# A change to a kernel

A Trainium2 kernel in raw Bass. Each change is traced through the code before it is run; then its result is given, and at the end why.

## The inputs

From the reference program:

~~~python
D_MODEL = 1024
BATCH = 1
SEQ = 1024
DEPTH = 1
CHUNK = 64
N_META = 16
BLOCK = 128
HEAD_DIM = 64
SWA_WINDOW = 128
SWA_WIN_CHUNKS = SWA_WINDOW // CHUNK
SWA_Q_HEADS = 8
SWA_KV_HEADS = 2
SWA_GROUP = SWA_Q_HEADS // SWA_KV_HEADS
SWA_WIDTH = SWA_Q_HEADS * HEAD_DIM
SWA_KV_WIDTH = SWA_KV_HEADS * HEAD_DIM
FOX_HEADS = 8
FOX_WIDTH = FOX_HEADS * HEAD_DIM
RMS_EPS = 1e-6
ATTN_SCALE = HEAD_DIM ** -0.5
NEG_INF = -1e30
IN_SPLITS = (SWA_WIDTH, SWA_KV_WIDTH, SWA_KV_WIDTH, SWA_WIDTH,
             FOX_WIDTH, FOX_WIDTH, FOX_WIDTH, FOX_WIDTH, FOX_HEADS,
             D_MODEL, D_MODEL)
D_IN = sum(IN_SPLITS)
kernel_name = "hybrid_swa_sink_fox_gated_block"
_drawn_inputs = setup_inputs
def setup_inputs(seed: int = 0) -> dict:
    key = jax.random.key(seed)
    ks = jax.random.split(key, 12)
    f32 = jnp.float32
    x = jax.random.normal(ks[0], (BATCH, SEQ, D_MODEL), f32)
    meta_tokens = jax.random.normal(ks[1], (N_META, D_MODEL), f32)
    g_pre = 1.0 + 0.1 * jax.random.normal(ks[2], (DEPTH, D_MODEL), f32)
    w_in = jax.random.normal(ks[3], (DEPTH, D_MODEL, D_IN), f32) * D_MODEL ** -0.5
    b_forget = 3.0 + 0.5 * jax.random.normal(ks[4], (DEPTH, FOX_HEADS), f32)
    b_gate = 0.1 * jax.random.normal(ks[5], (DEPTH, 2, D_MODEL), f32)
    sinks = 0.5 * jax.random.normal(ks[6], (DEPTH, SWA_KV_HEADS, SWA_GROUP), f32)
    w_up_swa = jax.random.normal(ks[7], (DEPTH, SWA_WIDTH, D_MODEL), f32) * SWA_WIDTH ** -0.5
    w_up_fox = jax.random.normal(ks[8], (DEPTH, FOX_WIDTH, D_MODEL), f32) * FOX_WIDTH ** -0.5
    w_out = jax.random.normal(ks[9], (DEPTH, D_MODEL, D_MODEL), f32) * D_MODEL ** -0.5
    g_post = 1.0 + 0.1 * jax.random.normal(ks[10], (DEPTH, D_MODEL), f32)
    return {"x": x, "meta_tokens": meta_tokens, "g_pre": g_pre, "w_in": w_in,
            "b_forget": b_forget, "b_gate": b_gate, "sinks": sinks,
            "w_up_swa": w_up_swa, "w_up_fox": w_up_fox, "w_out": w_out, "g_post": g_post}
def setup_inputs(seed=0):
    import zlib
    import numpy as np
    out = dict(_drawn_inputs(seed))
    spreads = {}
    factors = {}
    for name, (base, spread) in spreads.items():
        noise = np.random.default_rng([zlib.crc32(name.encode()), seed]).standard_normal(out[name].shape)
        drawn = base * np.exp(spread * noise) if base else spread * noise
        out[name] = __import__('jax').numpy.asarray(drawn.astype(out[name].dtype))
    for name, factor in factors.items():
        out[name] = (out[name] * factor).astype(out[name].dtype)
    return out
~~~

## The kernel

This version passes the check below. Parts that the changes do not touch are left out, as marked.

~~~python
from contextlib import ExitStack
import numpy as np
import concourse.bass as bass
from concourse import mybir
F32 = mybir.dt.float32
F32R = mybir.dt.float32r
BF16 = mybir.dt.bfloat16
ALU = mybir.AluOpType
ACT = mybir.ActivationFunctionType
P = 128
D_MODEL = 1024
SEQ = 1024
N_META = 16
LENGTH = SEQ + N_META
HEAD = 64
HEADS = 8
CHUNK = 64
KT = D_MODEL // P
NQ = SEQ // P
BANK = 512
EPS = 1e-6
SCALE = HEAD ** -0.5
MASK = -1e30
BIG = 3e38
PAIRS = 4
W_SWA = N_META + CHUNK + P
W_SLOTS = 8
F_LOW = 32
A_ROWS = N_META + CHUNK
COL_QA, COL_KA, COL_VA, COL_ZA = 0, 512, 640, 768
COL_QF, COL_KF, COL_VF, COL_ZF = 1280, 1792, 2304, 2816
COL_FF, COL_GA, COL_GF = 3328, 3336, 4360
ALL_TOKENS = [(0, 352), (352, 352), (704, 336)]
EARLY_TOKENS = [(0, N_META + 2 * P)] + [(N_META + 2 * P * x, 2 * P) for x in range(1, 4)]
REAL_TOKENS = [(N_META + 2 * P * x, 2 * P) for x in range(4)]
OUT_GROUPS = [(0, 4), (4, 2), (6, 2)]
U_RING = 4
EARLY_CHUNKS = 12
FILL = {("s", 11): (2, 1, 1, 1, 1, 1, 2, 2), ("s", 8): (1,) * NQ, ("f", 12): (2, 2, 1, 1, 2, 1, 2, 1), ("f", 8): (1,) * NQ}
POOL_GAINS = (3, 4, 6, 7, 8)
S_RING = 3
T_RING = 2
PT_RING = 3
BOTH = 2
COPY_ENGINE = ("act", "act", "dve", "dve", "act")
class Step:
    def __init__(self, kind, name=None, entry=None, c=None, t0=None, w=None, last=None, n=None, i=None, b=None,
                 d=None, half=None, t=None, k=None):
        self.kind = kind
        self.name = name
        self.entry = entry
        self.c = c
        self.t0 = t0
        self.w = w
        self.last = last
        self.n = n
        self.i = i
        self.b = b
        self.d = d
        self.half = half
        self.t = t
        self.k = k
        self.stage = None
        self.groups = []
        self.pieces = []
        self.first_piece = None
        self.last_piece = None
        self.n_tiles = None
def entries_of():
    out = [("f", 0), ("ks", 0), ("qs", 0), ("vs", 0)]
    for j in range(PAIRS):
        out += [("kf", j), ("qf", j), ("vf", j)]
        out += ([("qs", j + 1)] if j + 1 < PAIRS else []) + [("zs", j)] + ([("zf", j - 1)] if j else [])
    out += [("zf", PAIRS - 1)]
    for d in range(KT):
        out += [("ga", d), ("gf", d), ("up", d)]
    for _ in OUT_GROUPS:
        out += [("out", d) for d in range(KT)]
    return out
def item_of(stage, t):
    if stage[0] == "s":
        tiles = [(0, A_ROWS), (A_ROWS, P)]
        pieces = [(0, W_SWA)]
    else:
        tiles = [(0, N_META)] + [(N_META + P * j, P) for j in range(t + 1)]
        n = t + 1
        k = -(-(N_META + P * n) // BANK)
        per = [n // k + (1 if x < n % k else 0) for x in range(k)]
        per.sort()
        pieces, at = [], 0
        for x, c in enumerate(per):
            w = P * c + (N_META if x == 0 else 0)
            pieces.append((at, w))
            at += w
    return tiles, pieces
def schedule():
    entries = entries_of()
    number = {}
    for e, name in enumerate(entries):
        number.setdefault(name, []).append(e)
    steps = []
# ... lines 102 to 107 left out
        for c, (t0, w) in enumerate(ranges):
# ... lines 109 to 183 left out
    for d in range(KT):
        for b, g in enumerate(("ga", "gf")):
            for c in range(2):
                steps.append(Step("gate", b=b, d=d, c=c, entry=number[(g, d)][0], last=c == 1))
                if d == 0 and b == 0 and c == 0:
                    steps.append(Step("split_y"))
        ups = [[Step("up", b=b, d=d, c=c, entry=number[("up", d)][0], last=b == 1 and c == 1) for b in range(2)]
               for c in range(2)]
        if d < KT - 1:
            steps += ups[0] + ups[1]
        else:
            splits = [[Step("split_m", d=x, c=c, k=KT * c + x) for x in range(KT)] for c in range(2)]
            steps += splits[0][:3] + ups[0] + splits[0][3:] + ups[1]
    for g, (n0, n) in enumerate(OUT_GROUPS):
        for d in range(KT):
            steps.append(Step("out", half=g, d=d, t0=n0 * P, w=n * P, entry=number[("out", d)][g], last=True,
                              k=KT * g + d))
            if g == 0 and d == 0:
                steps += splits[1]
            if g and d % 2 and d // 2 < OUT_GROUPS[g - 1][1]:
                steps += [Step("natural", n=OUT_GROUPS[g - 1][0] + d // 2, half=part) for part in range(2)]
            if g and d % 2 == 0 and 1 <= d // 2 <= OUT_GROUPS[g - 1][1]:
                steps += [Step(kind, n=OUT_GROUPS[g - 1][0] + d // 2 - 1) for kind in ("root", "finish")]
            if g == 2 and d == 0:
                steps += [Step("root", n=3), Step("finish", n=3)]
            if g == len(OUT_GROUPS) - 1 and d == KT - 2:
                steps += [Step("natural", n=x, half=0) for x in range(n0, n0 + n)]
    steps += [Step("natural", n=x, half=1) for x in range(n0, n0 + n)] + [
        Step(kind, n=x) for kind in ("root", "finish") for x in range(n0, n0 + n)]
    timed, seen = [], 5
    for st in steps:
        if st.entry is not None and st.kind != "split_w" and (
                st.entry > 2):
            while seen < len(entries) and seen <= st.entry + (2 if st.kind == "out" else 1):
                timed.append(Step("split_w", entry=seen))
                seen += 1
        timed.append(st)
    steps = timed
    n_piece = n_group = n_pgroup = n_chunk = n_natural = 0
    freed = {"act": 0, "dve": 0}
    for st in steps:
# ... lines 225 to 243 left out
        elif st.kind in ("close", "last_pv", "y_copy"):
# ... lines 245 to 268 left out
    for st in steps:
# ... lines 270 to 274 left out
    for st in steps:
# ... lines 276 to 292 left out
    steps = woven
    return entries, steps, owner, totals
def groups_of(st):
    return st.groups if st.kind in ("values", "open") else []
def build(nc, x, meta_tokens, g_pre, w_in, b_forget, b_gate, sinks, w_up_swa, w_up_fox, w_out, g_post,
          ident_in, const_in, rows_in, out):
    entries, steps, owner, totals = schedule()
    items_done_groups = {}
    for st in steps:
        if st.kind == "open":
            items_done_groups[st.i] = st.groups[-1]
    x_v = x.rearrange("b (n p) d -> (b n) p d", p=P)
# ... lines 305 to 309 left out
    neg_c_dram = nc.dram_tensor("neg_c_dram", (HEADS, LENGTH), F32).ap()
    with ExitStack() as ctx:
        def sb(name, shape, dt=F32, on=ctx):
            return on.enter_context(nc.sbuf_tensor(name, shape, dt))
        def sem(name):
            return ctx.enter_context(nc.semaphore(name))
        PS = ctx.enter_context(nc.psum_tensor("PS", [P, 8, BANK], F32))
        S_BANK, T_BANK, Y_BANK, PJ_BANK = 0, 3, 5, 6
# ... lines 318 to 328 left out
        stat = sb("stat", [P, 10, NQ + 1])
# ... lines 330 to 359 left out
        mrg = ExitStack()
        y_hi = sb("y_hi", [P, 2 * PAIRS, SEQ], F32R, on=mrg)
        y_lo = sb("y_lo", [P, 2 * PAIRS, SEQ], F32R, on=mrg)
        tanh_g = sb("tanh_g", [P, 2, 2, BANK], on=mrg)
        gated = sb("gated", [P, 2, 2, BANK], on=mrg)
        mrg.close()
        fin = ExitStack()
        o_t = sb("o_t", [P, 2, KT, BANK], on=fin)
        g_post_row = sb("g_post_row", [P, D_MODEL], on=fin)
        x_again = sb("x_again", [P, NQ, D_MODEL], on=fin)
        result = sb("result", [P, 2, D_MODEL], on=fin)
        squares2 = sb("squares2", [P, D_MODEL], on=fin)
        fin.close()
        ident_b = const[:, 0:P]
        causal = const[:, P:2 * P]
        alibi = const[:, 2 * P:].rearrange("p (h w) -> p h w", h=HEADS)
        ones_row = rows[0:1, 0:P]
        first_block_row = rows[0:1, P:P + A_ROWS]
        meta_far_row = rows[0:1, P + A_ROWS:].rearrange("o (h n) -> o h n", h=HEADS)
        x_t = [v_a[:, :, :].rearrange("p a b -> p (a b)")] + [y[:, i, :] for i in range(NQ - 1)]
        x_t.append(p_t[:, 0:2, :].rearrange("p a b -> p (a b)"))
# ... lines 381 to 390 left out
        w_raw = [w_raw_slots[:, 0], w_raw_slots[:, 1], w_raw_third[:, :, :], w_raw_fourth[:, :, :]]
        w_low = [w_low_slots[:, 0], w_low_slots[:, 1]] + [x[:, 0, 0:D_MODEL].rearrange("p (k c) -> p k c", k=KT)
                                                          for x in (qq_f, kk_f)]
        w_hi = [w_hi_slots[:, 0], w_hi_slots[:, 1]] + [x[:, 1, 0:D_MODEL].rearrange("p (k c) -> p k c", k=KT)
                                                       for x in (qq_f, kk_f)]
        for x in range(4):
            w_raw.append(y[:, :, 2 * P * x:2 * P * x + P])
            w_low.append(y_r[:, :, 2 * P * x:2 * P * x + P])
            w_hi.append(y_r[:, :, 2 * P * x + P:2 * P * (x + 1)])
        x_loaded = [sem(f"x_loaded{i}") for i in range(NQ + 1)]
        w_loaded = [sem(f"w_loaded{i}") for i in range(W_SLOTS)]
        const_loaded = sem("const_loaded")
        bf_loaded = sem("bf_loaded")
        g_pre_loaded = sem("g_pre_loaded")
        ident_loaded = sem("ident_loaded")
        neg_c_stored = sem("neg_c_stored")
        neg_c_loaded = sem("neg_c_loaded")
        again_loaded = [sem(f"again_loaded{i}") for i in range(NQ)]
        g_post_loaded = sem("g_post_loaded")
        out_stored = [sem(f"out_stored{i}") for i in range(2)]
# ... lines 411 to 454 left out
        out_done = sem("out_done")
        out_copied = sem("out_copied")
        natural_done = sem("natural_done")
        out_squared = sem("out_squared")
        out_var = sem("out_var")
        out_rooted = sem("out_rooted")
        result_scaled = sem("result_scaled")
        result_ready = {"pool": sem("result_ready_pool"), "dve": sem("result_ready_dve")}
        block = ctx.enter_context(nc.Block())
        first_out = len(entries) - KT * len(OUT_GROUPS)
        def slot_of(e):
            if e < 4:
                return e
            if e < first_out:
                return e % 2
            return (first_out % 2, (first_out + 1) % 2, 4, 5, 6, 7)[(e - first_out) % 6]
        def w_parts(e):
            kind, j = entries[e]
            slot = w_raw[slot_of(e)]
            if kind in ("qs", "zs"):
                base = COL_QA if kind == "qs" else COL_ZA
                return [(slot[:, :, g * HEAD:(g + 1) * HEAD],
                         w_v[:, :, base + (j + PAIRS * g) * HEAD:base + (j + PAIRS * g + 1) * HEAD])
                        for g in range(2)]
            if kind == "up":
                cols = slice(j * P, (j + 1) * P)
                return [(slot[g * HEAD:(g + 1) * HEAD, 0:PAIRS, :], wus_v[g][:, :, cols]) for g in range(2)] + [
                    (slot[:, PAIRS:KT, :], wuf_v[:, :, cols])]
            if kind == "f":
                return [(slot[:, :, 0:F_LOW], w_v[:, :, COL_FF:COL_FF + F_LOW])]
            if kind == "out":
                return [(slot, wo_v[:, :, j * P:(j + 1) * P])]
            base = {"ks": COL_KA, "vs": COL_VA, "qf": COL_QF, "kf": COL_KF, "vf": COL_VF, "zf": COL_ZF,
                    "ga": COL_GA, "gf": COL_GF}[kind] + j * P
            return [(slot, w_v[:, :, base:base + P])]
# ... lines 490 to 502 left out
        for st in steps:
# ... lines 504 to 532 left out
        def split_done(e):
            return (w_ready["pool"], e + 1) if e < by_pool else (w_ready["dve"], e - by_pool + 1)
        def groups_now(st):
            return st.groups[:2] if st.kind == "open" else st.n.groups[st.t + 2:st.t + 3]
        def bank4(bank, r):
            return PS[:, bank, :].rearrange("p (k t) -> p k t", k=4)[:, :, 0:r]
        def bank_of(k):
            return PJ_BANK + k % 2 if k >= EARLY_CHUNKS else U_RING + k % 4
        def high_part(st, h):
            part = slice(h * HEAD, (h + 1) * HEAD)
            if st.name[0] == "kf":
                return part, kk_f[part, h, st.t0:st.t0 + st.w]
            return part, (qq_f if st.name[0] == "qf" else qq_s)[part, h, st.t0 - N_META:st.t0 - N_META + st.w]
        def fox_keys_low(j):
            return v_t[:, :].bitcast(F32R) if j else qq_f[:, :, :].rearrange("p a b -> p (a b)")[:, 0:LENGTH]
        def key_places(g, k, half):
            src, dst = k[g * HEAD:(g + 1) * HEAD], kk_s[half * HEAD:(half + 1) * HEAD, g]
            real = src[:, N_META:].rearrange("p (n w) -> p n w", n=NQ)
            meta = src[:, 0:N_META].rearrange("p (o w) -> p o w", o=1).to_broadcast([HEAD, NQ - 1, N_META])
            return [(dst[:, :, A_ROWS:], real), (dst[:, 1:, N_META:A_ROWS], real[:, 0:NQ - 1, CHUNK:]),
                    (dst[:, 0, 0:A_ROWS], src[:, 0:A_ROWS]), (dst[:, 1:, 0:N_META], meta)]
        def store_halves(queue, n, who, before):
            for x in range(2):
                cols = slice(x * BANK, (x + 1) * BANK)
                queue.wait_ge(result_ready[who], before + x + 1)
                queue.dma_start(out_v[n][:, cols], result[:, n % 2, cols]).then_inc(out_stored[n % 2], 16)
        def natural(n):
            return PS[:, 4 + 2 * (n % 2):6 + 2 * (n % 2), :].rearrange("p a b -> p (a b)")
        def values_copies(g, tiles):
            what, n0 = tiles[0]
            bank = PS[:, T_BANK + g % T_RING, :]
            if (what, n0) == ("f", 0):
                return [(v_f[h * HEAD:h * HEAD + N_META, 0, h * HEAD:(h + 1) * HEAD],
                         bank[0:N_META, h * HEAD:(h + 1) * HEAD]) for h in range(2)]
            r = A_ROWS if what == "a" else P
            dst = {"a": v_a, "b": v_b, "f": v_f}[what][0:r, n0:n0 + len(tiles), :]
            return [(dst, bank[0:r, 0:P * len(tiles)].rearrange("p (n d) -> p n d", n=len(tiles)))]
        last_score_of_stage = {}
        for st in steps:
            if st.kind == "piece":
                last_score_of_stage[st.n.stage] = st.n
        CONST_LOADS = 5
        VALUES_COPIES = 3
        KEYS_PLACED = 8
        @block.sync
        def _(sp):
            def load_const(dst, src):
                sp.dma_start(dst, src).then_inc(const_loaded, 16)
            def load_w(e):
                if last_in_slot[e] is not None:
                    sp.wait_ge(*entry_end[last_in_slot[e]])
                elif e >= first_out:
                    sp.wait_ge(m_split, KT if slot_of(e) < 6 else 2 * KT)
                for dst, src in w_parts(e):
                    sp.dma_start(dst, src).then_inc(w_loaded[slot_of(e)], 16)
            def load_x(n):
                if n == 0:
                    sp.dma_start(x_t[0][0:N_META, :], meta_tokens).then_inc(x_loaded[0], 16)
                else:
                    sp.dma_start(x_t[n], x_v[n - 1]).then_inc(x_loaded[n], 16)
            with nc.allow_non_contiguous_dma(reason="small constants"):
                for n in range(3):
                    load_x(n)
                load_w(0)
                for n in range(3, 6):
                    load_x(n)
                sp.dma_start(bf[:, :], b_forget.rearrange("o h -> h o")).then_inc(bf_loaded, 16)
                load_w(1)
                load_x(6)
                load_w(2)
                load_x(7)
                load_x(8)
                load_const(const[:, :], const_in.bitcast(BF16))
                load_const(rows[:, :], rows_in.bitcast(BF16))
                load_const(sink[:, :], sinks.rearrange("o g h -> o (g h)").to_broadcast([P, HEADS]))
                for b in range(2):
                    load_const(half_bg[:, b, :], b_gate[0, b].rearrange("(k p) -> p k", p=P))
                for e in range(3, len(entries)):
                    nth = e - first_out
                    if nth == 4:
                        sp.wait_ge(m_ready, 2 * KT)
                        sp.wait_ge(up_done, 4 * KT)
                        sp.dma_start(g_post_row[:, :], g_post.to_broadcast([P, D_MODEL])).then_inc(g_post_loaded, 16)
                    if 4 <= nth < 4 + NQ:
                        n = nth - 4
                        sp.dma_start(x_again[:, n, :], x_v[n]).then_inc(again_loaded[n], 16)
                    load_w(e)
                    kind, j = entries[e - 2]
                    if kind == "kf":
                        if j == 0:
                            sp.wait_ge(neg_c_ready, 1)
                            sp.dma_start(neg_c_dram, neg_c_rows).then_inc(neg_c_stored, 16)
                            sp.wait_ge(neg_c_stored, 16)
                        else:
                            sp.wait_ge(logits_ready, last_score_of_stage[("f", j - 1)].last_piece[1] + 1)
                        for h in range(2):
                            sp.dma_start(neg_c[:, h, :], neg_c_dram[2 * j + h:2 * j + h + 1, :].to_broadcast(
                                [P, LENGTH])).then_inc(neg_c_loaded, 16)
                store_halves(sp, NQ - 1, "dve", 0)
        @block.gpsimd
        def _(pool):
            def split_lo(e):
                s = slot_of(e)
                pool.wait_ge(w_hi_ready, e + 1)
                if entries[e][0] == "f":
                    cols = slice(0, HEADS)
                    nc.gpsimd.tensor_tensor(w_hi[s][:, :, F_LOW:F_LOW + HEADS], w_raw[s][:, :, cols],
                                            w_hi[s][:, :, cols].bitcast(F32), ALU.subtract).then_inc(w_ready["pool"], 1)
                    return
                nc.gpsimd.tensor_tensor(w_low[s], w_raw[s], w_hi[s].bitcast(F32),
                                        ALU.subtract).then_inc(w_ready["pool"], 1)
            for st in steps:
                if st.kind == "split_w" and st.entry < by_pool:
                    split_lo(st.entry)
                if st.kind == "drain" and st.n.last and st.n.name[0] in ("kf", "qf", "qs"):
                    kind, j = st.n.name
                    pool.wait_ge(low_ready, low_target[(kind, j)])
                    for h in range(2):
                        here, there = slice(h * HEAD, (h + 1) * HEAD), slice((1 - h) * HEAD, (2 - h) * HEAD)
                        if kind == "kf":
                            dst, src = kk_f[there, h, :], fox_keys_low(j)[here, :]
                        else:
                            qq = qq_f if kind == "qf" else qq_s
                            dst, src = qq[there, h, :], qq[here, h, :]
                        pool.dma_start(dst, src).then_inc(stacked[kind], 16)
                if st.kind == "place_keys":
                    g = st.t
                    if g == 0:
                        pool.wait_ge(*drained[swa_keys_chunk])
                    for to, what in key_places(g, k_s_lo, 1 - g):
                        pool.dma_start(to, what).then_inc(stacked["ks"], 16)
                if st.kind == "u_square" and st.n in POOL_GAINS:
                    if st.n == POOL_GAINS[0]:
                        pool.wait_ge(g_pre_loaded, 16)
                    pool.wait_ge(x_squared, st.n + 1)
                    nc.gpsimd.tensor_tensor(x_t[st.n], x_t[st.n], g_pre_row[:, :], ALU.mult).then_inc(x_gained, 1)
                if st.kind == "finish" and st.n < NQ - 1:
                    n = st.n
                    pool.wait_ge(again_loaded[n], 16)
                    for x in range(1 if n < NQ - 2 else 2):
                        cols = slice(0, D_MODEL) if n < NQ - 2 else slice(x * BANK, (x + 1) * BANK)
                        pool.wait_ge(result_scaled, n + x + 1)
                        nc.gpsimd.tensor_tensor(result[:, n % 2, cols], result[:, n % 2, cols],
                                                x_again[:, n, cols], ALU.add).then_inc(result_ready["pool"], 1)
                if st.kind == "up" and st.b == 1:
                    pool.wait_ge(up_gated, 4 * st.d + 2 * st.c + 2)
                    nc.gpsimd.tensor_tensor(y[:, st.d, st.c * BANK:(st.c + 1) * BANK], gated[:, 0, st.c, :],
                                            gated[:, 1, st.c, :], ALU.add).then_inc(m_ready, 1)
        @block.scalar
        def _(act):
            def split_hi(e):
                s = slot_of(e)
                act.wait_ge(w_loaded[s], w_target[e])
                cols = slice(0, F_LOW if entries[e][0] == "f" else P)
                nc.scalar.activation(w_hi[s][:, :, cols], w_raw[s][:, :, cols], ACT.Copy).then_inc(w_hi_ready, 1)
            with nc.allow_non_contiguous_dma(reason="a broadcast row"):
                act.dma_start(g_pre_row, g_pre.to_broadcast([P, D_MODEL])).then_inc(g_pre_loaded, 16)
                act.dma_start(ident[:, :], ident_in).then_inc(ident_loaded, 16)
            def store(n):
                act.wait_ge(result_ready["pool"], n + 1)
                act.dma_start(out_v[n], result[:, n % 2, :]).then_inc(out_stored[n % 2], 16)
            act.wait_ge(cleared, 1)
            nc.scalar.activation(stat[:, 9, 0:1], stat[:, 9, 1:2], ACT.Sqrt).then_inc(x_rooted, 1)
            for st in steps:
                if st.kind == "split_w":
                    split_hi(st.entry)
                elif st.kind == "u_square":
# ... lines 700 to 704 left out
                    nc.scalar.activation(squares[0:r, :], x_t[n][0:r, :], ACT.Square,
                                         accum_out=stat[0:r, 0, n:n + 1]).then_inc(x_squared, 1)
                elif st.kind == "u_var":
                    n = st.n
                    act.wait_ge(var_ready, n + 1)
                    nc.scalar.activation(stat[:, 2, n:n + 1], stat[:, 1, n:n + 1], ACT.Sqrt).then_inc(x_rooted, 1)
                elif st.kind == "u_copy":
                    n = st.n
# ... lines 713 to 724 left out
                elif st.kind == "drain":
# ... lines 726 to 735 left out
                    elif kind == "ks":
                        nc.scalar.activation(k_s_hi[:, st.t0:st.t0 + st.w], src, ACT.Copy).then_inc(swa_keys_high, 1)
                    elif kind in ("kf", "qf", "qs"):
                        if st.name == ("qf", 0) and st.c == 0:
# ... lines 740 to 751 left out
                elif st.kind == "piece":
                    k, st = st.n.first_piece + st.t, st.n
                    b = st.i % 2
                    for h in range(2):
# ... lines 756 to 761 left out
                        nc.scalar.activation(probs_ring[b][:, h, 0:width], probs_ring[b][:, h, 0:width], ACT.Exp, bias=bias,
                                             scale=-1.0, accum_out=den[:, b, h:h + 1]).then_inc(exp_done, 1)
                        if st.stage[0] == "s":
                            hh = st.stage[1] + PAIRS * h
# ... lines 766 to 796 left out
                elif st.kind == "out":
                    act.wait_ge(out_done, st.k + 1)
                    if st.half >= 2:
                        act.wait_ge(natural_done, 2 * OUT_GROUPS[st.half - 1][0])
                    nc.scalar.activation(o_t[:, st.half % 2, st.d, 0:st.w], PS[:, st.k % 4, 0:st.w],
                                         ACT.Copy).then_inc(out_copied, 1)
                elif st.kind == "natural":
                    n, half = st.n, st.half
                    if n == NQ - 2 and half == 0:
                        store(n - 1)
                    act.wait_ge(natural_done, st.k + 1)
                    if st.k:
                        act.wait_ge(out_squared, st.k)
                    nc.scalar.activation(squares2[:, 0:BANK], natural(n)[:, half * BANK:(half + 1) * BANK], ACT.Square,
                                         accum_out=stat[:, (4, 8)[half], n:n + 1]).then_inc(out_squared, 1)
                elif st.kind == "root":
                    n = st.n
                    act.wait_ge(out_var, n + 1)
                    nc.scalar.activation(stat[:, 6, n:n + 1], stat[:, 5, n:n + 1], ACT.Sqrt).then_inc(out_rooted, 1)
                elif st.kind == "finish" and 0 < st.n < NQ - 2:
                    store(st.n - 1)
            store_halves(act, NQ - 2, "pool", NQ - 2)
            act.wait_ge(out_stored[0], 16 * (NQ // 2 + 1))
            act.wait_ge(out_stored[1], 16 * (NQ // 2 + 1))
        @block.vector
        def _(dve):
            chain = [0]
            def link(ins):
                chain[0] += 1
                ins.then_inc(dve_chain, 1)
                dve.wait_ge(dve_chain, chain[0])
            def root(base, n):
                b, h, t = (stat[:, base + x, n:n + 1] for x in (1, 2, 3))
                link(nc.vector.reciprocal(t, h))
                link(nc.vector.scalar_tensor_tensor(out=t, in0=t, scalar=b, in1=h, op0=ALU.mult, op1=ALU.add))
                return nc.vector.reciprocal(t, t)
            def norm(st):
# ... lines 834 to 843 left out
                for h in range(2):
                    nc.vector.tensor_scalar(probs_ring[b][:, h, own], probs_ring[b][:, h, own],
                                            rec[:, b, h:h + 1], None, ALU.mult).then_inc(normed, 1)
            nc.vector.memset(stat[:, :, :], 1.0).then_inc(cleared, 1)
            nc.vector.memset(f_ones, 1.0).then_inc(cleared, 1)
            nc.vector.memset(v_f[:, 0, :], 0.0).then_inc(cleared, 1)
            nc.vector.memset(meta_probs[:, :, :], 0.0).then_inc(cleared, 1)
            for st in steps:
                if st.kind == "split_w" and st.entry >= by_pool:
                    s = slot_of(st.entry)
                    dve.wait_ge(w_hi_ready, st.entry + 1)
                    nc.vector.tensor_tensor(w_low[s], w_raw[s], w_hi[s].bitcast(F32),
                                            ALU.subtract).then_inc(w_ready["dve"], 1)
                elif st.kind == "u_var":
                    n = st.n
                    dve.wait_ge(x_squared, n + 1)
                    nc.vector.tensor_scalar(stat[:, 1, n:n + 1], stat[:, 0, n:n + 1], 0.25 / D_MODEL, 0.25 * EPS,
                                            ALU.mult, ALU.add).then_inc(var_ready, 1)
                elif st.kind == "u_newton":
                    dve.wait_ge(x_rooted, st.n + 2)
                    root(0, st.n).then_inc(x_newton, 1)
                elif st.kind == "u_norm":
# ... lines 866 to 870 left out
                    if n in POOL_GAINS:
                        dve.wait_ge(x_gained, POOL_GAINS.index(n) + 1)
                        nc.vector.tensor_scalar(x_t[n], x_t[n], stat[:, 3, n:n + 1], None,
                                                ALU.mult).then_inc(x_normed, 1)
                        continue
                    nc.vector.scalar_tensor_tensor(out=x_t[n][0:r, :], in0=x_t[n][0:r, :],
                                                   scalar=stat[0:r, 3, n:n + 1], in1=g_pre_row[0:r, :], op0=ALU.mult,
                                                   op1=ALU.mult).then_inc(x_normed, 1)
                elif st.kind == "u_lo":
                    n = st.n
# ... lines 881 to 888 left out
                elif st.kind == "drain":
# ... lines 890 to 893 left out
                    if kind == "f":
# ... lines 895 to 897 left out
                        nc.vector.tensor_tensor(f_x[:, tok], f_x[:, tok], src[F_LOW:F_LOW + HEADS, :],
                                                ALU.add).then_inc(chunk_drained, 1)
                    elif kind == "ks":
                        tok = slice(st.t0, st.t0 + st.w)
# ... lines 902 to 916 left out
                    elif kind in ("vs", "vf"):
                        if kind == "vf" and st.c == 0:
                            dve.wait_ge(stacked["kf"], 32 * (st.name[1] + 1))
                        nc.vector.tensor_copy(v_t[:, st.t0:st.t0 + st.w], src).then_inc(chunk_drained, 1)
                        if kind == "vs" and st.last:
                            dve.wait_ge(*drained[st.k])
# ... lines 923 to 928 left out
                    else:
# ... lines 930 to 937 left out
                        nc.vector.scalar_tensor_tensor(out=yy, in0=zz, scalar=0.5, in1=yy, op0=ALU.mult,
                                                       op1=ALU.mult).then_inc(z_used, 1)
                elif st.kind == "place_keys":
                    for to, what in key_places(st.t, k_s_hi, st.t):
                        dve.wait_ge(*drained[swa_keys_chunk])
                        nc.vector.tensor_copy(to, what.bitcast(F32)).then_inc(swa_keys_placed, 1)
                elif st.kind == "forget" and st.t == 0:
                    dve.wait_ge(const_loaded, 16 * CONST_LOADS)
                    nc.vector.tensor_scalar(half_bg[:, :, :], half_bg[:, :, :], 0.5, None, ALU.mult
                                            ).then_inc(cleared, 1)
                    nc.vector.tensor_scalar(neg_sink[:, :], sink[:, :], -1.0, None, ALU.mult).then_inc(cleared, 1)
                    dve.wait_ge(cleared, 6)
                    dve.wait_ge(*drained[2 * len(EARLY_TOKENS) - 2])
# ... lines 951 to 953 left out
                elif st.kind == "forget":
                    dve.wait_ge(f_back, 2)
                    link(nc.vector.tensor_tensor(f_x, f_x, f_e, ALU.add))
                    nc.vector.tensor_tensor_scan(neg_c_rows, f_ones, f_x, 0.0, ALU.mult,
                                                 ALU.add).then_inc(neg_c_ready, 1)
                elif st.kind == "values":
                    for g, who, v, tiles in st.groups:
# ... lines 961 to 1006 left out
                elif st.kind == "up":
# ... lines 1008 to 1011 left out
                    nc.vector.scalar_tensor_tensor(out=gated[:, st.b, st.c, :], in0=tanh_g[:, st.b, st.c, :],
                                                   scalar=1.0, in1=PS[:, 4 + 2 * st.b + st.c, :], op0=ALU.add,
                                                   op1=ALU.mult).then_inc(up_gated, 1)
                elif st.kind == "split_m":
                    dve.wait_ge(m_hi_ready, st.k + 1)
                    tok = slice(st.c * BANK, (st.c + 1) * BANK)
                    nc.vector.scalar_tensor_tensor(out=m_lo[:, st.d, tok], in0=y[:, st.d, tok], scalar=0.5,
                                                   in1=m_hi[:, st.d, tok].bitcast(F32), op0=ALU.mult,
                                                   op1=ALU.subtract).then_inc(m_split, 1)
                elif st.kind == "natural":
                    n = st.n
                    dve.wait_ge(out_squared, st.k + 1)
                    if st.half == 0:
                        link(nc.vector.tensor_scalar(stat[:, 9, n:n + 1], stat[:, 4, n:n + 1], 0.25 / D_MODEL,
                                                     0.25 * EPS, ALU.mult, ALU.add))
                    else:
                        nc.vector.scalar_tensor_tensor(out=stat[:, 5, n:n + 1], in0=stat[:, 8, n:n + 1],
                                                       scalar=0.25 / D_MODEL, in1=stat[:, 9, n:n + 1], op0=ALU.mult,
                                                       op1=ALU.add).then_inc(out_var, 1)
                elif st.kind == "root":
                    dve.wait_ge(out_rooted, st.n + 1)
                    link(root(4, st.n))
                elif st.kind == "finish":
                    n = st.n
                    if n == 0:
                        dve.wait_ge(g_post_loaded, 16)
                    if n >= 2:
                        dve.wait_ge(out_stored[n % 2], 16 * (n // 2))
                    for x in range(1 if n < NQ - 2 else 2):
                        cols = slice(0, D_MODEL) if n < NQ - 2 else slice(x * BANK, (x + 1) * BANK)
                        nc.vector.scalar_tensor_tensor(out=result[:, n % 2, cols], in0=natural(n)[:, cols],
                                                       scalar=stat[:, 7, n:n + 1], in1=g_post_row[:, cols],
                                                       op0=ALU.mult, op1=ALU.mult).then_inc(result_scaled, 1)
                    if n == NQ - 1:
                        dve.wait_ge(again_loaded[n], 16)
                        for x in range(2):
                            cols = slice(x * BANK, (x + 1) * BANK)
                            dve.wait_ge(result_scaled, n + 2 + x)
                            nc.vector.tensor_tensor(result[:, n % 2, cols], result[:, n % 2, cols],
                                                    x_again[:, n, cols], ALU.add).then_inc(result_ready["dve"], 1)
        @block.tensor
        def _(pe):
            def three(dst, e, k, hi, lo, first, last):
                s = slot_of(e)
                pe.matmul(dst, w_hi[s][:, k, :], hi, start=first, stop=False)
                pe.matmul(dst, w_hi[s][:, k, :], lo, start=False, stop=False)
                return pe.matmul(dst, w_low[s][:, k, :], hi, start=False, stop=last)
            def free_bank_of(g):
                if g >= T_RING:
                    who, v = owner[g - T_RING]
                    pe.wait_ge(group_freed[who], v)
            pe.wait_ge(ident_loaded, 16)
            for st in steps:
                if st.kind in ("project", "gate", "up", "out"):
                    pe.wait_ge(*split_done(st.entry))
                if st.kind == "u_norm":
                    n = st.n
# ... lines 1069 to 1156 left out
                    def transposes(n):
                        g, pg, who, v, tiles = st.groups[n]
                        free_bank_of(g)
                        for j, (h, x_, c0, w) in enumerate(tiles):
                            pe.wait_ge(normed, 2 * st.i + min(h, 1) + 1)
                            src = meta_probs[:, b, :] if h == BOTH else probs_ring[b][:, h, c0:c0 + w]
                            ins = pe.transpose(PS[0:w, T_BANK + g % T_RING, j * P:(j + 1) * P], src, ident[:, :])
                        ins.then_inc(transposed, 1)
# ... lines 1165 to 1212 left out
                elif st.kind == "out":
# ... lines 1214 to 1217 left out
                    if st.k >= 4:
                        pe.wait_ge(out_copied, st.k - 3)
                    tok = slice(st.t0, st.t0 + st.w)
                    for k in range(KT):
                        if st.k == 0:
                            pe.wait_ge(m_split, k + 1)
                        ins = three(PS[:, st.k % 4, 0:st.w], st.entry, k, m_hi[:, k, tok], m_lo[:, k, tok], k == 0,
                                    k == KT - 1)
                    ins.then_inc(out_done, 1)
                elif st.kind == "natural":
                    n = st.n
                    g = sum(1 for n0, _ in OUT_GROUPS if n0 <= n) - 1
                    if st.k == 0:
                        pe.wait_ge(up_gated, 4 * KT)
                    pe.wait_ge(out_copied, KT * g + 4 * (st.half + 1))
                    if n >= 2:
                        pe.wait_ge(result_scaled, n - 1)
                    t = n - OUT_GROUPS[g][0]
                    for d in range(4 * st.half, 4 * st.half + 4):
                        ins = pe.transpose(PS[:, 4 + 2 * (n % 2) + d // 4, (d % 4) * P:(d % 4 + 1) * P],
                                           o_t[:, g % 2, d, t * P:(t + 1) * P], ident[:, :])
                    ins.then_inc(natural_done, 1)
_INS = ["x", "meta_tokens", "g_pre", "w_in", "b_forget", "b_gate", "sinks", "w_up_swa", "w_up_fox", "w_out",
        "g_post"]
def constants():
    def bf16_bits(a):
        return (np.ascontiguousarray(a, np.float32).view(np.uint32) >> 16).astype(np.uint16)
    slopes = 2.0 ** -np.arange(1, HEADS + 1)
# ... lines 1246 to 1259 left out
def kernel(**inputs):
# ... lines 1261 to 1266 left out
    for name, a in data.items():
        arrays[f"in_{name}_dram"] = a
        args.append(nc.dram_tensor(f"in_{name}_dram", a.shape, mybir.dt.from_np(a.dtype), kind="ExternalInput").ap())
    args.append(nc.dram_tensor("out_dram", (1, SEQ, D_MODEL), F32, kind="ExternalOutput").ap())
# ... lines 1271 to 1273 left out
~~~

## The check

Each version is built for the chip and then run in the instruction-level simulator with its race detector on. The run must end, and the outputs must be finite and agree with the reference within bounds. A version can fail by a data race, a semaphore race, a deadlock, NaN or inf, wrong values, a read of memory that it has not written, or a refusal by the build. The simulator fills memory that was never written with NaN and refuses most reads of bytes that still belong to an earlier tile.

## Change 1, to the kernel above

~~~diff
--- before.py
+++ after.py
@@ -24,7 +24,7 @@
 BIG = 3e38
 PAIRS = 4
 W_SWA = N_META + CHUNK + P
-W_SLOTS = 8
+W_SLOTS = 10
 F_LOW = 32
 A_ROWS = N_META + CHUNK
 COL_QA, COL_KA, COL_VA, COL_ZA = 0, 512, 640, 768
@@ -41,6 +41,7 @@
 S_RING = 3
 T_RING = 2
 PT_RING = 3
+AGAIN_RING = 3
 BOTH = 2
 COPY_ENGINE = ("act", "act", "dve", "dve", "act")
 class Step:
@@ -74,8 +75,7 @@
     out += [("zf", PAIRS - 1)]
     for d in range(KT):
         out += [("ga", d), ("gf", d), ("up", d)]
-    for _ in OUT_GROUPS:
-        out += [("out", d) for d in range(KT)]
+    out += [("out", d) for d in range(KT)]
     return out
 def item_of(stage, t):
     if stage[0] == "s":
@@ -194,21 +194,25 @@
         else:
             splits = [[Step("split_m", d=x, c=c, k=KT * c + x) for x in range(KT)] for c in range(2)]
             steps += splits[0][:3] + ups[0] + splits[0][3:] + ups[1]
+    def naturals(n, parts):
+        cuts = (0, 4, KT) if parts == 2 else (0, 4, KT - 1, KT)
+        return [Step("natural", n=n, half=x, t0=cuts[x], w=cuts[x + 1] - cuts[x], last=x == parts - 1)
+                for x in range(parts)]
     for g, (n0, n) in enumerate(OUT_GROUPS):
         for d in range(KT):
-            steps.append(Step("out", half=g, d=d, t0=n0 * P, w=n * P, entry=number[("out", d)][g], last=True,
+            steps.append(Step("out", half=g, d=d, t0=n0 * P, w=n * P, entry=number[("out", d)][0], last=True,
                               k=KT * g + d))
             if g == 0 and d == 0:
                 steps += splits[1]
             if g and d % 2 and d // 2 < OUT_GROUPS[g - 1][1]:
-                steps += [Step("natural", n=OUT_GROUPS[g - 1][0] + d // 2, half=part) for part in range(2)]
+                steps += naturals(OUT_GROUPS[g - 1][0] + d // 2, 2)
             if g and d % 2 == 0 and 1 <= d // 2 <= OUT_GROUPS[g - 1][1]:
                 steps += [Step(kind, n=OUT_GROUPS[g - 1][0] + d // 2 - 1) for kind in ("root", "finish")]
             if g == 2 and d == 0:
                 steps += [Step("root", n=3), Step("finish", n=3)]
-            if g == len(OUT_GROUPS) - 1 and d == KT - 2:
-                steps += [Step("natural", n=x, half=0) for x in range(n0, n0 + n)]
-    steps += [Step("natural", n=x, half=1) for x in range(n0, n0 + n)] + [
+            if g == len(OUT_GROUPS) - 1 and d == KT - 3:
+                steps += [naturals(x, 3)[0] for x in range(n0, n0 + n)]
+    steps += [naturals(x, 3)[part] for part in (1, 2) for x in range(n0, n0 + n)] + [
         Step(kind, n=x) for kind in ("root", "finish") for x in range(n0, n0 + n)]
     timed, seen = [], 5
     for st in steps:
@@ -366,9 +370,14 @@
         fin = ExitStack()
         o_t = sb("o_t", [P, 2, KT, BANK], on=fin)
         g_post_row = sb("g_post_row", [P, D_MODEL], on=fin)
-        x_again = sb("x_again", [P, NQ, D_MODEL], on=fin)
+        x_again = sb("x_again", [P, AGAIN_RING, D_MODEL], on=fin)
         result = sb("result", [P, 2, D_MODEL], on=fin)
-        squares2 = sb("squares2", [P, D_MODEL], on=fin)
+        squares2 = sb("squares2", [P, BANK], on=fin)
+        w_hi_late = sb("w_hi_late", [P, 2, KT, P], F32R, on=fin)
+        late = ExitStack()
+        w_raw_late = sb("w_raw_late", [P, 2, KT, P], on=late)
+        late.close()
+        w_low_late = sb("w_low_late", [P, 2, KT, P], F32R, on=fin)
         fin.close()
         ident_b = const[:, 0:P]
         causal = const[:, P:2 * P]
@@ -397,6 +406,10 @@
             w_raw.append(y[:, :, 2 * P * x:2 * P * x + P])
             w_low.append(y_r[:, :, 2 * P * x:2 * P * x + P])
             w_hi.append(y_r[:, :, 2 * P * x + P:2 * P * (x + 1)])
+        for x in range(2):
+            w_raw.append(w_raw_late[:, x])
+            w_low.append(w_low_late[:, x])
+            w_hi.append(w_hi_late[:, x])
         x_loaded = [sem(f"x_loaded{i}") for i in range(NQ + 1)]
         w_loaded = [sem(f"w_loaded{i}") for i in range(W_SLOTS)]
         const_loaded = sem("const_loaded")
@@ -461,13 +474,13 @@
         result_scaled = sem("result_scaled")
         result_ready = {"pool": sem("result_ready_pool"), "dve": sem("result_ready_dve")}
         block = ctx.enter_context(nc.Block())
-        first_out = len(entries) - KT * len(OUT_GROUPS)
+        first_out = len(entries) - KT
         def slot_of(e):
             if e < 4:
                 return e
             if e < first_out:
                 return e % 2
-            return (first_out % 2, (first_out + 1) % 2, 4, 5, 6, 7)[(e - first_out) % 6]
+            return (first_out % 2, (first_out + 1) % 2, 4, 5, 6, 7, 8, 9)[e - first_out]
         def w_parts(e):
             kind, j = entries[e]
             slot = w_raw[slot_of(e)]
@@ -581,7 +594,7 @@
             def load_w(e):
                 if last_in_slot[e] is not None:
                     sp.wait_ge(*entry_end[last_in_slot[e]])
-                elif e >= first_out:
+                elif 4 <= slot_of(e) < 8:
                     sp.wait_ge(m_split, KT if slot_of(e) < 6 else 2 * KT)
                 for dst, src in w_parts(e):
                     sp.dma_start(dst, src).then_inc(w_loaded[slot_of(e)], 16)
@@ -608,14 +621,10 @@
                 for b in range(2):
                     load_const(half_bg[:, b, :], b_gate[0, b].rearrange("(k p) -> p k", p=P))
                 for e in range(3, len(entries)):
-                    nth = e - first_out
-                    if nth == 4:
+                    if slot_of(e) == 8:
                         sp.wait_ge(m_ready, 2 * KT)
                         sp.wait_ge(up_done, 4 * KT)
                         sp.dma_start(g_post_row[:, :], g_post.to_broadcast([P, D_MODEL])).then_inc(g_post_loaded, 16)
-                    if 4 <= nth < 4 + NQ:
-                        n = nth - 4
-                        sp.dma_start(x_again[:, n, :], x_v[n]).then_inc(again_loaded[n], 16)
                     load_w(e)
                     kind, j = entries[e - 2]
                     if kind == "kf":
@@ -628,6 +637,10 @@
                         for h in range(2):
                             sp.dma_start(neg_c[:, h, :], neg_c_dram[2 * j + h:2 * j + h + 1, :].to_broadcast(
                                 [P, LENGTH])).then_inc(neg_c_loaded, 16)
+                for n in range(NQ):
+                    if n >= AGAIN_RING:
+                        sp.wait_ge(result_ready["pool"], n - AGAIN_RING + 1)
+                    sp.dma_start(x_again[:, n % AGAIN_RING, :], x_v[n]).then_inc(again_loaded[n], 16)
                 store_halves(sp, NQ - 1, "dve", 0)
         @block.gpsimd
         def _(pool):
@@ -673,7 +686,7 @@
                         cols = slice(0, D_MODEL) if n < NQ - 2 else slice(x * BANK, (x + 1) * BANK)
                         pool.wait_ge(result_scaled, n + x + 1)
                         nc.gpsimd.tensor_tensor(result[:, n % 2, cols], result[:, n % 2, cols],
-                                                x_again[:, n, cols], ALU.add).then_inc(result_ready["pool"], 1)
+                                                x_again[:, n % AGAIN_RING, cols], ALU.add).then_inc(result_ready["pool"], 1)
                 if st.kind == "up" and st.b == 1:
                     pool.wait_ge(up_gated, 4 * st.d + 2 * st.c + 2)
                     nc.gpsimd.tensor_tensor(y[:, st.d, st.c * BANK:(st.c + 1) * BANK], gated[:, 0, st.c, :],
@@ -807,8 +820,9 @@
                     act.wait_ge(natural_done, st.k + 1)
                     if st.k:
                         act.wait_ge(out_squared, st.k)
-                    nc.scalar.activation(squares2[:, 0:BANK], natural(n)[:, half * BANK:(half + 1) * BANK], ACT.Square,
-                                         accum_out=stat[:, (4, 8)[half], n:n + 1]).then_inc(out_squared, 1)
+                    cols = slice(st.t0 * P, (st.t0 + st.w) * P)
+                    nc.scalar.activation(squares2[:, 0:st.w * P], natural(n)[:, cols], ACT.Square,
+                                         accum_out=stat[:, (4, 8, 0)[half], n:n + 1]).then_inc(out_squared, 1)
                 elif st.kind == "root":
                     n = st.n
                     act.wait_ge(out_var, n + 1)
@@ -1024,10 +1038,16 @@
                     if st.half == 0:
                         link(nc.vector.tensor_scalar(stat[:, 9, n:n + 1], stat[:, 4, n:n + 1], 0.25 / D_MODEL,
                                                      0.25 * EPS, ALU.mult, ALU.add))
+                        continue
+                    row, before = 5 if st.last else 1, 9 if st.half == 1 else 1
+                    ins = nc.vector.scalar_tensor_tensor(out=stat[:, row, n:n + 1],
+                                                         in0=stat[:, (4, 8, 0)[st.half], n:n + 1],
+                                                         scalar=0.25 / D_MODEL, in1=stat[:, before, n:n + 1],
+                                                         op0=ALU.mult, op1=ALU.add)
+                    if st.last:
+                        ins.then_inc(out_var, 1)
                     else:
-                        nc.vector.scalar_tensor_tensor(out=stat[:, 5, n:n + 1], in0=stat[:, 8, n:n + 1],
-                                                       scalar=0.25 / D_MODEL, in1=stat[:, 9, n:n + 1], op0=ALU.mult,
-                                                       op1=ALU.add).then_inc(out_var, 1)
+                        link(ins)
                 elif st.kind == "root":
                     dve.wait_ge(out_rooted, st.n + 1)
                     link(root(4, st.n))
@@ -1048,7 +1068,7 @@
                             cols = slice(x * BANK, (x + 1) * BANK)
                             dve.wait_ge(result_scaled, n + 2 + x)
                             nc.vector.tensor_tensor(result[:, n % 2, cols], result[:, n % 2, cols],
-                                                    x_again[:, n, cols], ALU.add).then_inc(result_ready["dve"], 1)
+                                                    x_again[:, n % AGAIN_RING, cols], ALU.add).then_inc(result_ready["dve"], 1)
         @block.tensor
         def _(pe):
             def three(dst, e, k, hi, lo, first, last):
@@ -1229,11 +1249,11 @@
                     g = sum(1 for n0, _ in OUT_GROUPS if n0 <= n) - 1
                     if st.k == 0:
                         pe.wait_ge(up_gated, 4 * KT)
-                    pe.wait_ge(out_copied, KT * g + 4 * (st.half + 1))
+                    pe.wait_ge(out_copied, KT * g + st.t0 + st.w)
                     if n >= 2:
                         pe.wait_ge(result_scaled, n - 1)
                     t = n - OUT_GROUPS[g][0]
-                    for d in range(4 * st.half, 4 * st.half + 4):
+                    for d in range(st.t0, st.t0 + st.w):
                         ins = pe.transpose(PS[:, 4 + 2 * (n % 2) + d // 4, (d % 4) * P:(d % 4 + 1) * P],
                                            o_t[:, g % 2, d, t * P:(t + 1) * P], ident[:, :])
                     ins.then_inc(natural_done, 1)
~~~

### Trace

1. The diff, hunk by hunk.
   - `W_SLOTS` goes 8→10 (two more `w_loaded` semaphores), and `AGAIN_RING = 3` is new.
   - `entries_of` lists the eight "out" entries once.
   - `naturals(n, parts)` cuts d into 0-4-8 or 0-4-7-8. Blocks 6 and 7 use three parts, and part 0 moves from after d=6 to after d=5.
   - The `fin` stack: `x_again` has 3 slots, `squares2` is [P, BANK], and `w_hi_late`, `w_raw_late`, `w_low_late` are new.
   - Weight slots 8 and 9; `first_out`, `slot_of`, the `load_w` wait and the place of the `g_post` load.
   - `x_again` loads move after the weight loop, with a ring wait on `result_ready["pool"]`.
   - ACT squares part columns into stat rows 4, 8, 0; DVE sums through rows 9, 1, 5.
   - PE transposes d from `st.t0` to `st.t0 + st.w`, waiting on `out_copied`.

2. Space. `mrg` takes 32768+32768+8192+8192 = 81920 bytes per partition. New `fin`: `o_t` 0-32768, `g_post_row` to 36864, `x_again` to 49152, `result` to 57344, `squares2` to 59392, `w_hi_late` to 67584, and `w_raw_late` and `w_low_late` both to 75776. The old `fin` was also 81920, so the area shrinks.

3. Are the new bytes free when written? `w_raw_late` covers parts of `tanh_g` and `gated`; `w_hi_late` covers the end of `y_lo` and part of `tanh_g`. At `slot_of(e) == 8` SP waits `m_ready` 16 and `up_done` 32. The first means every Pool add has read `gated`, hence every DVE read of `tanh_g` came before it; the second means the up matmuls have finished with `y_lo`. ACT writes `w_hi_late` only after `w_loaded[8]` or `[9]`, which follows those waits. `result` is first written at finish 0, after `g_post_loaded`. `squares2` follows `natural_done`, issued behind the ups on PE, whose matmuls complete in program order according to the Trainium skill's TensorE page. These overlays are ordered.

4. Do `w_raw_late` and `w_low_late` on the same bytes spoil the split? DVE computes `w_low[s] = w_raw[s] - w_hi[s]` elementwise, with output exactly on in0, and `w_hi` elsewhere. An exact overlap element by element keeps the value. Each name is written before it is read: DMA writes `w_raw_late`, DVE writes `w_low_late`, ACT writes `w_hi_late`.

5. Slots. The entries number 4 + (5+6+6+5) + 1 + 24 = 51, so `first_out` = 51, and nth 0..7 go to slots 1, 0, 4, 5, 6, 7, 8, 9. Each late slot is loaded once, so weights persist through all three groups. Slots 4 and 5 keep `m_split` 8, slots 6 and 7 `m_split` 16; slots 8 and 9 do not touch y. `split_w` for nth 4 precedes out d=2, after `splits[1]`, so no wait loop forms. Group 1 needs the second token half of `m_lo`: PE has by then waited for entry nth 4, whose load followed `m_split` 16. The counting of `w_target`, `last_in_slot`, `entry_end` and `by_pool` is left out.

6. The `x_again` ring. n=3 waits for 1 Pool add (finish 0, slot 0), n=5 for 3, n=7 for 5 (finish 4, slot 1). Each add releases exactly the slot reloaded. Finish 0 needs load 0, the `g_post` load and the out weight loads, all ahead of the blocked SP wait. SP's last stores need finish 7, whose load is already issued. No deadlock.

7. Early part 0 of blocks 6 and 7, after d=5. Finish 5 sits at d=4, so PE's `result_scaled` 5 and 6 are reachable. PE needs `out_copied` 16+0+4 = 20, given by d=3. ACT's `store(5)` waits for 6 Pool adds; DVE finish 5 needs stores 1 and 3, issued earlier. The late `o_t` rewrite waits `natural_done` 8, which is the four two-part blocks of group 0. That count still holds.

8. The sums. In three parts: row 9 from row 4 (linked), row 1 = row 8·c + row 9 (linked), row 5 = row 0·c + row 1 with `out_var`. Two-part blocks go row 9 to row 5. One `out_var` per block. Rows 0 and 1 served the input norm long before. Values agree.

9. PSUM of the three parts. For n=6 the banks are 4 and 5. Part 0 fills bank 4. Part 1 (d=4..6) writes bank 5 columns 0-383, and part 2 (d=7) writes bank 5 columns 384-511. For n=7 parts 1 and 2 likewise share bank 7. Formerly each half had a bank to itself.

   Does anything hold PE's part 2 until ACT has squared part 1? The tail order is part 1 of 6, part 1 of 7, part 2 of 6, part 2 of 7, with k = 14, 15, 16, 17 if natural steps are numbered in order. PE's waits for part 2 of n=6 are `out_copied` ≥ 16+7+1 = 24 and `result_scaled` ≥ 5. Neither mentions `out_squared`.

10. ACT's side. It copies out d=7 (making `out_copied` 24) before any tail square. Then it waits `natural_done` 15 and runs `activation(squares2[:, 0:384], natural(6)[:, 512:896])`, reading bank 5 on all 128 partitions. PE can finish both part 1s on `out_copied` 23 while ACT copies d=7. The 24th increment then releases PE's part 2 write to bank 5 and, from ACT's own order, the square reading bank 5. Both start at about the same time. The bytes are disjoint, but the bank and all four quadrants are the same. The Trainium skill's PSUM page states that a TensorE write against a ScalarE read in one bank and quadrant collides even at disjoint columns, and that the hardware does not arbitrate. The same pair occurs for n=7 in bank 7.

11. Could another wait separate them? `natural_done` orders part 1 before its own square only. ACT's `out_squared` waits and DVE's links stand on other engines; PE reads neither. `up_gated` applies at k=0 only. So the pair is unordered on every schedule, and close in time on the natural one.

12. Weighing. Space, slot reuse, the ring, the stat rows and progress all close on printed lines. What remains is PE writing bank 5 (and 7) while ACT may read it, with no semaphore between. The outputs would probably be right in value, since columns are disjoint, so the expected first failure is a PSUM bank conflict. The remaining doubt is whether accesses to disjoint columns of a bank are reported.

Verdict before the run: it fails with a data race (chance of passing: 20 in 100).

### Result

The version failed with a data race.

~~~text
PsumBankConflict: PSUM bank conflict (core 0): PE WRITE(PS) and the earlier Activation READ(PS) both use PSUM bank 5, partitions 0-31, and nothing orders them: the earlier instruction is Activation instruction #629 and engine PE is only synchronized with Activation instructions through #628.
Prior Instruction I-1779 : ACT Activation wait:S[out_squared]>=14 out=[dt.float32@squares2_set:[[512, 128], [1, 384]], dt.float32@stat_set+78:[[90, 128], [1, 1]]] in=[dt.float32@PS_set+2560:[[4096, 128], [1, 384]], 0, 1, 0] func=ActivationFunctionType.Square  update:S[out_squared]++1
Current Instruction I-11157 :  PE Matmult wait:S[result_scaled]>=5 out=[dt.float32@PS_set+2944:[[4096, 128], [1, 128]]] in=[dt.float32@ident_set:[[128, 128], [1, 128]], dt.float32@o_t_set+3584:[[8192, 128], [1, 128]]] start_tensor_calc=True stop_tensor_calc=True is_transpose=True tile_size=(128, 128) tile_position=(0, 0)  update:S[natural_done]++1
~~~

## Trying a fix

Step 10 found it: Activation's square I-1779 (wait 14, columns 512-895) reads bank 5, while PE's I-11157 (`result_scaled` 5) transposes into columns 896-1023. Step 11 names the missing edge. Part 2, numbers 16 and 17, needs `out_squared` 15 and 16, covering bank 7 too.

~~~diff
--- before.py
+++ after.py
@@ -1251,4 +1251,6 @@
                         pe.wait_ge(up_gated, 4 * KT)
                     pe.wait_ge(out_copied, KT * g + st.t0 + st.w)
+                    if st.half == 2:
+                        pe.wait_ge(out_squared, st.k - 1)
                     if n >= 2:
                         pe.wait_ge(result_scaled, n - 1)
~~~

For blocks 6 and 7 the wait `st.k - 1` gives 15 and 16, exactly the end of each block's part 1 square. Both squares need only earlier PE transposes, so no wait loop forms. Later `out_squared` increments follow the counted ones in Activation's order. The numbering code is left out, but the message's 14 agrees with it. The remaining risk is a second fault in the last steps; the banks, stat rows and stores there appear ordered. Chance of passing: 91 in 100.

The patched version passed the check.

The run confirms that PE's missing wait was the reported fault, and the check found no second one behind it; the patched version was not run on a chip. The patch cures the fault with no more order than needed and keeps all of the change. It gives up the overlap of the d=7 transpose with the square of the same block's part 1. Cutting at the bank edge instead would take the third part back.

## Why change 1 failed

The rule, from the Trainium skill's PSUM page, goes by bank and 32-partition quadrant: a TensorE write against a ScalarE read needs order even at disjoint columns. Before the change each half had its own bank, and reuse by block n+2 was ordered through `result_scaled`, whose DVE instruction follows the root and both squares. A chip would be harmed if the accesses overlap: that page gives PSUM_COLLISION and wrong data for colliding reads (not run).

The trace in hindsight. Steps 9 to 11 decided it: the shared bank, the wait for 5 and the number 14 of the first tail square hold.

The weighing in step 12 does not hold for a chip: "The outputs would probably be right in value, since columns are disjoint". The Trainium skill's PSUM page says that colliding reads mostly return wrong data, disjoint columns included. The result also settles that step's doubt: disjoint columns of a bank are reported.

Step 5 leaves `w_target`, `last_in_slot`, `entry_end` and `by_pool` unchecked because their lines are left out, so step 12 claims too much where it says that slot reuse and progress "all close on printed lines"; for those parts only the passing run speaks. Step 10's "at about the same time" is a timing guess that the finding does not need.

The patched version keeps the late slots, the `x_again` ring and the three parts, so steps 2 to 8 met no refusal in the check.

To carry over. When one engine's fill of a PSUM tile is cut into finer parts while another engine reads finished parts, check that no two parts share a bank in the same 32-partition quadrant, or that the writer waits for the reader of the earlier part; disjoint columns do not separate them.
